# A change to a kernel

A Trainium2 kernel in Tile. Each change is traced through the code before it is run; then its result is given, and at the end why.

## The inputs

From the reference program:

~~~python
D_MODEL = 1024
BATCH = 1
SEQ = 512
DEPTH = 2
GRID_W = 64
CTX_LEN = 256
EPS = 1e-6
D_MIX = D_MODEL
A_WIDTH = D_MIX // 4
A_HEADS = 4
A_HEAD_DIM = A_WIDTH // A_HEADS
CHUNK = 128
B_WIDTH = D_MIX // 2
SSM_GROUP = 16
SSM_GROUPS = B_WIDTH // SSM_GROUP
SSM_STATE = 64
C_WIDTH = D_MIX - A_WIDTH - B_WIDTH
POOL_WINDOWS = (2, 4, 8, 16)
POOL_GROUP = C_WIDTH // len(POOL_WINDOWS)
D_IN = 2 * A_WIDTH + B_WIDTH + C_WIDTH
D_FF = ((-(-8 * D_MODEL // 3) + 255) // 256) * 256
kernel_name = "hybrid_gmlp_s5_pool_dit_prefix"
~~~

The reference program's inputs, by name, type and shape:

~~~text
x: float32 [1, 512, 1024]
c: float32 [1, 1024]
ctx: float32 [1, 256, 1024]
c_ctx: float32 [1024]
w_mod: float32 [2, 1024, 6144]
b_mod: float32 [2, 6144]
norm_mix_pre: float32 [2, 1024]
norm_mix_post: float32 [2, 1024]
norm_ffn_pre: float32 [2, 1024]
norm_ffn_post: float32 [2, 1024]
w_in: float32 [2, 1024, 1280]
w_out: float32 [2, 1024, 1024]
sgu_w: float32 [2, 4, 128, 128]
sgu_b: float32 [2, 4, 128]
ssm_lam_re: float32 [2, 2, 32, 64]
ssm_lam_im: float32 [2, 2, 32, 64]
ssm_log_dt: float32 [2, 2, 32]
ssm_b_re: float32 [2, 2, 32, 64, 16]
ssm_b_im: float32 [2, 2, 32, 64, 16]
ssm_c_re: float32 [2, 2, 32, 16, 64]
ssm_c_im: float32 [2, 2, 32, 16, 64]
ssm_d: float32 [2, 32, 16]
glu_w: float32 [2, 512, 512]
glu_b: float32 [2, 512]
pool_w: float32 [2, 4, 64, 64]
pool_scale: float32 [2, 256]
ffn_w_gate: float32 [2, 1024, 2816]
ffn_w_up: float32 [2, 1024, 2816]
ffn_w_down: float32 [2, 2816, 1024]
~~~

## The kernel

This version passes the check below. Parts that the changes do not touch are left out, as marked.

~~~python
import math
from contextlib import ExitStack
import numpy as np
import concourse.bass as bass
import concourse.tile as tile
from concourse import mybir
from concourse._compat import with_exitstack
F32 = mybir.dt.float32
F32R = mybir.dt.float32r
AF = mybir.ActivationFunctionType
ALU = mybir.AluOpType
D = 1024
SEQ = 512
CTX = 256
DEPTH = 2
D_IN = 1280
D_FF = 2816
NF = D_FF // 128
G = 32
EPS = 1e-6
POOL_WINDOWS = (2, 4, 8, 16)
NCH = 96
# ... lines 23 to 63 left out
def tile_backbone(ctx, tc, A, out, dbg=None):
    nc = tc.nc
    V, S, GP, PE = nc.vector, nc.scalar, nc.gpsimd, nc.tensor
    dma = nc.sync.dma_start
    PS = bass.MemoryType.PSUM
    cst = ctx.enter_context(tc.tile_pool(name="cst", bufs=1))
    big = ctx.enter_context(tc.tile_pool(name="big", bufs=5))
    wp = ctx.enter_context(tc.tile_pool(name="wp", bufs=2))
    q4p = ctx.enter_context(tc.tile_pool(name="q4p", bufs=8))
    sp = ctx.enter_context(tc.tile_pool(name="sp", bufs=1))
    pp = ctx.enter_context(tc.tile_pool(name="pp", bufs=4, space=PS))
    dr = ctx.enter_context(tc.tile_pool(name="dr", bufs=1, space=bass.MemoryType.DRAM))
    cnt = [0]
    def nm(s):
        cnt[0] += 1
        return f"{s}_{cnt[0]}"
    def q4(shape, dt=F32, s="q4"):
        return q4p.tile(shape, dt, tag="q4", name=nm(s))
# ... lines 82 to 90 stand in the diff
    def split(raw, hi, lo):
        S.copy(hi, raw)
        V.tensor_sub(lo, raw, hi)
    def wblock(src, shape):
        raw = wp.tile(shape, F32, tag="raw", name=nm("raw"), bufs=3)
        dma(raw, src)
        hi = wp.tile(shape, F32R, tag="whi", name=nm("whi"), bufs=2)
        lo = wp.tile(shape, F32R, tag="wlo", name=nm("wlo"), bufs=2)
        split(raw, hi, lo)
        return hi, lo
    def mm3(ps, lhi, llo, rhi, rlo, start, stop):
        PE.matmul(ps, lhi, rhi, start=start, stop=False, skip_group_check=True)
        PE.matmul(ps, lhi, rlo, start=False, stop=False, skip_group_check=True)
        PE.matmul(ps, llo, rhi, start=False, stop=stop, skip_group_check=True)
    def mm(ps, lhsT, rhs, start=True, stop=True, **k):
        PE.matmul(ps, lhsT, rhs, start=start, stop=stop, skip_group_check=True, **k)
    def bc(ap, shape):
        return ap.to_broadcast(shape)
    ident = cst.tile([128, 128], F32, name="ident")
    dma(ident, A["k_id"])
    rows = q4([16, 128], s="crows")
# ... lines 112 to 115 left out
    mask01 = cst.tile([128, 1, NCH], F32, name="mask01")
# ... lines 117 to 122 left out
    ps = aux()
    PE.transpose(ps[:, :16], rows, ident[:16, :16])
    S.activation(csil[:, :, 0], ps[:, 0:8], AF.Silu)
    S.activation(csil[:, :, 1], ps[:, 8:16], AF.Silu)
    vecT = cst.tile([128, 60], F32, name="vecT")
    cols = [cst.tile([128, 4, 2, 8], F32, name=f"cols{l}") for l in range(DEPTH)]
    def rsq(ss, n, scale):
        t = sp.tile([128, 4], F32, tag="rs1", name=nm("rs1"), bufs=4)
        r = sp.tile([128, 4], F32, tag="rs2", name=nm("rs2"), bufs=8)
# ... lines 132 to 139 stand in the diff
            mm(ps[32 * j:32 * j + 32, :256], bc(ident[0:1, 0:1], [1, 32]),
               bm[:, 256 * j:256 * j + 256], start=True, stop=False, tile_position=(0, 32 * j))
        for k in range(8):
            raw = wp.tile([128, 1024], F32, tag="raw", name=nm("wm"), bufs=3)
            dma(raw, A["w_mod"][l, k * 128:(k + 1) * 128, m * 1024:(m + 1) * 1024])
# ... lines 145 to 156 stand in the diff
        for r in range(2):
            o = cols[l][:, q, r, :].rearrange("p (j h) -> p h j", h=2)
            if npcol is None:
                V.tensor_copy(o, pv[:, :, :, r])
            else:
# ... lines 162 to 187 stand in the diff
        return ss[:, 0:1]
    def norm_tile(x, xn=None):
        if xn is None:
            xn = q4([128, 1024], s="xn")
        ss = sumsq(x, xn)
        r = rsq(ss, 1, 1.0 / D)
        V.tensor_scalar(xn, x, r[:, 0:1], None, op0=ALU.mult)
        return xn
    def to_hT(l, sub, pr, xns, hhi, hlo):
        lane = 1 if pr == 0 else 0
        for k2 in range(4):
            ps = aux()
            for kk in range(2):
                for i in range(2):
                    k = 2 * k2 + kk
                    PE.transpose(ps[:, 256 * kk + 128 * i:256 * kk + 128 * i + 128],
                                 xns[i][:, 128 * k:128 * k + 128], ident)
            for kk in range(2):
                k = 2 * k2 + kk
                h32 = sp.tile([128, 256], F32, tag="h32", name=nm("h32"), bufs=2)
                S.activation(h32, ps[:, 256 * kk:256 * kk + 256], AF.Identity,
                             scale=cols[l][:, 2 * sub, lane, k:k + 1],
                             bias=cols[l][:, 2 * sub + 1, lane, k:k + 1])
                o = (slice(None), k, slice(256 * pr, 256 * pr + 256))
                V.tensor_copy(hhi[o], h32)
                V.tensor_sub(hlo[o], h32, hhi[o])
    xd = {}
    ssm = {}
    def ssm_params():
        n = [0]
        def st(s=None):
            n[0] += 1
            return sp.tile([128, 64], F32, tag=f"pr{n[0]}", name=nm("pr"))
        ldt = sp.tile([128, 4], F32, tag="ldt", name="ldt")
        dma(ldt[:, 0:1], A["ssm_log_dt"].rearrange("l k (g o) -> (l k g) o", o=1))
        raw = q4([128, 8, 64], s="praw")
# ... lines 224 to 239 left out
        V.tensor_scalar(a, lre, dt, None, op0=ALU.mult)
        V.tensor_scalar(th, lim, dt, None, op0=ALU.mult)
        V.tensor_scalar(k, th, 1.0 / (2 * math.pi), MAGIC, op0=ALU.mult, op1=ALU.add)
        V.tensor_scalar(k, k, MAGIC, None, op0=ALU.subtract)
# ... lines 244 to 250 left out
        S.activation(sh, r, AF.Sin, scale=0.5)
# ... lines 252 to 255 left out
        V.tensor_scalar(E1, E1, 1.0, None, op0=ALU.subtract)
        h, u = W[:, 8], W[:, 9]
        V.tensor_scalar(h, a, 0.1, 1.0, op0=ALU.mult, op1=ALU.add)
# ... lines 259 to 263 left out
        V.tensor_scalar(u, u, 0.25, None, op0=ALU.is_lt)
# ... lines 265 to 267 left out
        V.tensor_scalar(ea, E1, 1.0, None, op0=ALU.add)
# ... lines 269 to 287 left out
        PT = cst.tile([128, 7, 2, G], F32, name="PT")
        for b0, b1 in ((0, 4), (4, 7)):
# ... lines 290 to 295 left out
            pv = ps[:, :128 * (b1 - b0)].rearrange("p (i l k g) -> p i l k g", l=2, k=2, g=G)
# ... lines 297 to 301 left out
        lam = {1: (PT[:, 0], PT[:, 1])}
        PW = cst.tile([128, 4, 2, G], F32, name="PW")
        UW = cst.tile([128, 7, 2, 2, G], F32, name="UW")
# ... lines 305 to 312 left out
        lam[2] = (PW[:, 0], PW[:, 1])
        lam[4] = (PW[:, 2], PW[:, 3])
        csq(lam[2], lam[1])
        csq(lam[4], lam[2])
# ... lines 317 to 319 left out
        up = [(UW[:, i, 0], UW[:, i, 1]) for i in range(7)]
        csq(up[0], (u4[:, 0], u4[:, 1]))
        for i in range(1, 7):
            csq(up[i], up[i - 1])
        r8 = PT[:, 6]
        for _ in range(3):
            V.tensor_mul(r8, r8, r8)
        ssm["lam"], ssm["q"], ssm["up"], ssm["r8"] = lam, (PT[:, 2], PT[:, 3]), up, r8
    def cmul(eng, o, a_, b_, t1, t2):
        eng.tensor_tensor(t1, a_[0], b_[0], op=ALU.mult)
        eng.tensor_tensor(t2, a_[1], b_[1], op=ALU.mult)
        eng.tensor_tensor(o[0], t1, t2, op=ALU.subtract)
        eng.tensor_tensor(t1, a_[0], b_[1], op=ALU.mult)
# ... lines 333 to 339 stand in the diff
        Bt, Ct = [], []
        for n_, s_ in enumerate(("re", "im")):
            b = bcl[:, n_].rearrange("p (g h) -> p g h", h=16)
            c = bcl[:, 2 + n_].rearrange("p (k q) -> p k q", k=2)
            for k in range(2):
                dma(b[64 * k:64 * k + 64], A[f"ssm_b_{s_}"][l, k, gs].rearrange("g p h -> p g h"))
                dma(c[:, k, :], A[f"ssm_c_{s_}"][l, k, gs].rearrange("g h p -> (g h) p"))
            Bt.append(b)
            Ct.append(c)
        def par(pair, n):
            return [bc(p[:, l, gs][:, :, None], [128, 8, n]) for p in pair]
        small = q4([128, 5, 8, 16], s="small")
# ... lines 352 to 424 stand in the diff
        K_ = dr.tile([8, 16, 240], F32, name=nm("Kd"))
# ... lines 426 to 447 stand in the diff
        dma(raw, A["sgu_w"][l].rearrange("h p q -> p h q"))
        ps = aux()
        for h in range(4):
            PE.transpose(ps[:, 128 * h:128 * h + 128], raw[:, h], ident)
        S.copy(wsT.rearrange("p h q -> p (h q)"), ps)
        pbd = cst.tile([128, 2, 128], F32, name=nm("pbd"), tag="pbd")
        V.memset(pbd, 0.0)
        for w in range(4):
# ... lines 456 to 463 stand in the diff
        bag = sp.tile([128, 4, 2], F32, tag="bag", name=nm("bag"), bufs=2)
        for h in range(4):
            V.bn_stats(bst[:, h], uv[:, 256 + 64 * h:256 + 64 * h + 64])
            V.bn_aggr(bag[:, h], bst[:, h])
        r = rsq(bag[:, :, 1], 4, 1.0)
        for h in range(4):
            V.tensor_scalar(vn[:, 64 * h:64 * h + 64], uv[:, 256 + 64 * h:256 + 64 * h + 64],
                            bag[:, h, 0:1], r[:, h:h + 1], op0=ALU.subtract, op1=ALU.mult)
        ps2 = aux()
        for h in range(4):
            mm(ps2[:, 64 * h:64 * h + 64], wsT[:, h], vn[:, 64 * h:64 * h + 64])
        for h in range(4):
            V.scalar_tensor_tensor(a_[:, 64 * h:64 * h + 64], ps2[:, 64 * h:64 * h + 64],
                                   vecT[:, 44 + 4 * l + h:45 + 4 * l + h], uv[:, 64 * h:64 * h + 64],
                                   op0=ALU.add, op1=ALU.mult)
        ps3 = aux()
        for j in range(2):
            PE.transpose(ps3[:, 128 * j:128 * j + 128], a_[:, 128 * j:128 * j + 128], ident)
        pv = ps3[:, :256].rearrange("p (j t) -> p j t", j=2)
        o = slice(128 * i, 128 * i + 128)
        S.copy(mac[:, 0, 0:2, o], pv)
        V.tensor_sub(mac[:, 1, 0:2, o], pv, mac[:, 0, 0:2, o])
    def pool_tail(l, m, n, o, pbd, mac):
        ps = aux()
        for pr in range(2):
            mm(ps[:, n * pr:n * pr + n], pbd[:, pr], m[:, n * pr:n * pr + n])
        for pr in range(2):
# ... lines 491 to 495 left out
    def mix_C_lat(l, pz, i, pbd, mac):
        q = q4([128, 1024], s="cmix")
        S.copy(q[:, 0:256], pz)
        ps = aux()
        for w in range(4):
            mm(ps[64 * (w % 2):64 * (w % 2) + 64, 128 * (w // 2):128 * (w // 2) + 128],
               q[:, 64 * w:64 * w + 64], poolL[:, w], tile_position=(0, 64 * (w % 2)))
        S.copy(q[:, 256:512], ps[:, :256])
        pool_tail(l, q[:, 256:512], 128, slice(128 * i, 128 * i + 128), pbd, mac)
    def mix_C_ctx(l, pzs, pbd, mac):
        q = q4([128, 1024], s="cmixc")
        pcs = []
        for kb in range(2):
            S.copy(q[:, 256 * kb:256 * kb + 256], pzs[kb])
            pc = q4([128, 4, 256], s="pc")
            dma(pc, A["k_pc"][kb])
            pcs.append(pc)
        ps = aux()
        for w in range(4):
            for kb in range(2):
                mm(ps[64 * (w % 2):64 * (w % 2) + 64, 256 * (w // 2):256 * (w // 2) + 256],
                   q[:, 256 * kb + 64 * w:256 * kb + 64 * w + 64], pcs[kb][:, w],
                   start=kb == 0, stop=kb == 1, tile_position=(0, 64 * (w % 2)))
# ... lines 519 to 537 stand in the diff
        U = sp.tile([128, 4, NCH], F32, tag="U", name=nm("U"), bufs=2)
        Ur = sp.tile([128, 4, NCH], F32, tag="Ur", name=nm("Ur"), bufs=1)
        S.copy(U, pv)
        S.copy(Ur[:, :, 0:32], pv[:, :, 31::-1])
        S.copy(Ur[:, :, 32:96], pv[:, :, 95:31:-1])
        Vp = []
        for i in range(2):
            ps = aux()
            vv = ps[:, :4 * NCH].rearrange("p (g c) -> p g c", g=4)
            for g in range(4):
                mm(vv[0:64, g], Et[:, 0, g, i], U[:, g], tile_position=(0, 0))
                mm(vv[64:128, g], Et[:, 1, g, i], Ur[:, g], tile_position=(0, 64))
            Vp.append(vv)
        return U, Vp, tab, Ft, Tw[0]
    def ssm_rot(l, bt, st, wk, lat_only):
        U, Vp, tab, Ft, T_ = st
        co, si = tab[:, 0], tab[:, 1]
# ... lines 555 to 564 left out
        V.tensor_tensor_scan(fl(Wr), fl(dec), fl(Wr), 0.0, op0=ALU.mult, op1=ALU.add)
        V.tensor_tensor_scan(fl(Wi), fl(dec), fl(Wi), 0.0, op0=ALU.mult, op1=ALU.add)
        Sr = sp.tile([128, 4, NCH], F32, tag="Sr", name=nm("Sr"), bufs=1)
        Si = sp.tile([128, 4, NCH], F32, tag="Si", name=nm("Si"), bufs=1)
# ... lines 569 to 582 left out
    def ssm_y(l, bt, st, SS, yq):
        U, Vp, tab, Ft, T_ = st
        Sr, Si = SS
        ps = aux()
        pv = ps.rearrange("p (g t h) -> p g t h", g=4, t=8)
        for g in range(4):
            o = ps[:96, 128 * g:128 * g + 128]
            mm(o, U[:, g], T_[:, 4 * (bt % 2) + g], start=True, stop=False)
            mm(o, Sr[:, g], Ft[:, 0, g], start=False, stop=False)
            mm(o, Si[:, g], Ft[:, 1, g], start=False, stop=True)
        S.activation(yq[:96, :, 4 * (bt % 2):4 * (bt % 2) + 4, :].rearrange("p t g h -> p g t h"),
# ... lines 594 to 600 stand in the diff
            oh = gT[:, 0, q, :].rearrange("p (c t) -> p t c", t=8)[:, 4 * hf:4 * hf + 4]
# ... lines 602 to 611 stand in the diff
        for k in range(0, 8, 2):
# ... lines 613 to 618 stand in the diff
        wk = [zslot[:, 4096 + 384 * i:4480 + 384 * i].rearrange("p (g c) -> p g c", g=4) for i in range(5)]
        for s in range(8):
            ps = acc()
# ... lines 622 to 631 stand in the diff
                hi, lo = wblock(w_in[:, k:k + 2, 0:512], [128, 2, 512])
                for kk in range(2):
                    for i in rnd:
                        o = slice(128 * i, 128 * i + 128)
# ... lines 636 to 642 stand in the diff
                if n % 2 == 0:
                    ps = acc()
                bk[i] = ps[:, 256 * (n % 2):256 * (n % 2) + 256]
            for k in range(0, 8, 4):
                hi, lo = wblock(w_in[:, k:k + 4, 1024:1280], [128, 4, 256])
                for kk in range(4):
                    for i in tiles:
                        o = slice(128 * i, 128 * i + 128)
                        mm3(bk[i], hhi[:, k + kk, o], hlo[:, k + kk, o], hi[:, kk], lo[:, kk],
                            k + kk == 0 and i % 2 == 0, k + kk == 7)
            if not lat_only:
# ... lines 654 to 673 stand in the diff
            filler(bt)
        mb = bigt([128, 2, 4, 768], F32R, "mb")
        tok0 = 256 if lat_only else 0
        nh = (768 - tok0) // 2
        glu = A["glu_w"][l].rearrange("(k p) c -> p k c", p=128)
        for mh in range(2):
            hi, lo = wblock(glu[:, :, 256 * mh:256 * mh + 256], [128, 4, 256])
            for mm_ in range(2):
                m = 2 * mh + mm_
                for h in range(2):
                    o = slice(tok0 + nh * h, tok0 + nh * h + nh)
                    ps = acc()
                    for k in range(4):
                        c_ = slice(128 * mm_, 128 * mm_ + 128)
                        mm3(ps[:, :nh], hi[:, k, c_], lo[:, k, c_], gT[:, 0, k, o], gT[:, 1, k, o],
                            k == 0, k == 3)
                    sg = q4([128, 2, 512], s="sg")
# ... lines 691 to 701 left out
    def residual(xt, halves, Gt, dst=None):
# ... lines 703 to 708 left out
        for h in range(2):
            c_ = slice(512 * h, 512 * h + 512)
            V.scalar_tensor_tensor(t[:, c_], halves[h], r[:, 0:1], Gt[:, c_], op0=ALU.mult, op1=ALU.mult)
        V.tensor_add(xt, xt, t)
        return t
    def out_proj(l, mac, mb, Gs):
        lat_only = l == DEPTH - 1
        tiles = list(range(2, 6)) if lat_only else list(range(6))
        w_out = A["w_out"][l].rearrange("(k p) c -> p k c", p=128)
        src = [(mac, 0), (mac, 1), (mb, 0), (mb, 1), (mb, 2), (mb, 3), (mac, 2), (mac, 3)]
        h2 = [bigt([128, 8, 768], F32R, "h2") for _ in range(2)]
        def run(rnd, h, pss):
            for k in range(0, 8, 2):
                hi, lo = wblock(w_out[:, k:k + 2, 512 * h:512 * h + 512], [128, 2, 512])
                for kk in range(2):
                    t_, c_ = src[k + kk]
                    for i in rnd:
                        o = slice(128 * i, 128 * i + 128)
                        mm3(pss[i], t_[:, 0, c_, o], t_[:, 1, c_, o], hi[:, kk], lo[:, kk],
                            k + kk == 0, k + kk == 7)
        pss = {i: (acc() if n < 4 else aux()) for n, i in enumerate(tiles)}
        run(tiles, 0, pss)
        m0 = {}
        mt = bigt([128, 6, 512], F32, "m0")
        for n, i in enumerate(tiles):
            m0[i] = mt[:, n]
            S.copy(m0[i], pss[i])
        half = len(tiles) // 2
        xns = {}
        for rnd in (tiles[:half], tiles[half:]):
            pss = {i: acc() for i in rnd}
            run(rnd, 1, pss)
            for i in rnd:
                xt = q4([128, 1024], s="xt")
                dma(xt, xd[i])
                t = residual(xt, (m0[i], pss[i]), Gs[1 if i < 2 else 0])
                xo = dr.tile([128, 1024], F32, name=nm("xd"))
                dma(xo, xt)
                xd[i] = xo
                xns[i] = norm_tile(xt, t)
# ... lines 749 to 760 stand in the diff
        wd = A["ffn_w_down"][l].rearrange("(f p) c -> p f c", p=128)
        act = [bigt([128, 8, 768], F32R, "act") for _ in range(2)]
        mt = bigt([128, 6, 1024], F32, "m")
# ... lines 764 to 769 stand in the diff
                pu = [acc() for _ in pieces]
                for whi, wlo, pb in ((ghi, glo, pg), (uhi, ulo, pu)):
                    for (o, n), ps in zip(pieces, pb):
                        for k in range(8):
                            mm3(ps[:, :n], whi[:, k], wlo[:, k], h2[0][:, k, o:o + n], h2[1][:, k, o:o + n],
                                k == 0, k == 7)
                for (o, n), p1, p2 in zip(pieces, pg, pu):
                    sg = q4([128, 512], s="fsg")
                    S.activation(sg[:, :n], p1[:, :n], AF.Silu)
                    V.tensor_mul(sg[:, :n], sg[:, :n], p2[:, :n])
                    S.copy(act[0][:, fl, o:o + n], sg[:, :n])
                    V.tensor_sub(act[1][:, fl, o:o + n], sg[:, :n], act[0][:, fl, o:o + n])
                filler(f)
            last = pi == 2
            def run(rnd, h, pss):
                for f in range(0, nf, 2):
                    hi, lo = wblock(wd[:, f0 + f:f0 + f + 2, 512 * h:512 * h + 512], [128, 2, 512])
                    for ff in range(2):
                        for i in rnd:
                            o = slice(128 * i, 128 * i + 128)
                            mm3(pss[i], act[0][:, f + ff, o], act[1][:, f + ff, o], hi[:, ff], lo[:, ff],
                                f + ff == 0, f + ff == nf - 1)
            def add(i, h, ps):
                d = mt[:, i, 512 * h:512 * h + 512]
                if pi == 0:
                    S.copy(d, ps)
                else:
                    V.tensor_add(d, d, ps)
# ... lines 798 to 804 stand in the diff
                for i in rnd:
                    add(i, h, pss[i])
                    if last and h == 1:
                        xt = q4([128, 1024], s="xt")
                        dma(xt, xd[i])
                        t = residual(xt, (mt[:, i, 0:512], mt[:, i, 512:1024]), Gs[1 if i < 2 else 0])
                        if lat_only:
                            dma(out[0, 128 * (i - 2):128 * (i - 2) + 128, :], xt)
                            continue
                        xo = dr.tile([128, 1024], F32, name=nm("xd"))
                        dma(xo, xt)
                        xd[i] = xo
                        dump(f"x1_{i}", xt)
                        xnn[i] = norm_tile(xt, t)
                        if i == 1:
                            hnext.extend(bigt([128, 8, 768], F32R, "h") for _ in range(2))
                        if i % 2 == 1:
                            to_hT(l + 1, 0, i // 2, (xnn[i - 1], xnn[i]), *hnext)
    xnn = {}
    hnext = []
    xts = {}
    vrow = q4([60, 128], s="vrow")
    for n_, r0, w in (("norm_mix_pre", 0, 16), ("norm_ffn_pre", 16, 16), ("glu_b", 32, 8),
                      ("pool_scale", 40, 4), ("sgu_b", 44, 8), ("ssm_d", 52, 8)):
        a_ = A[n_]
        if n_ == "sgu_b":
            s_ = a_.rearrange("l h q -> (l h) q")
        elif n_ == "ssm_d":
            s_ = a_.rearrange("l (b g) h -> (l b) (g h)", b=4)
        else:
            s_ = a_.rearrange("l (k p) -> (l k) p", p=128)
        dma(vrow[r0:r0 + w], s_)
    ps = aux()
    PE.transpose(ps[:, :60], vrow, ident[:60, :60])
    V.tensor_copy(vecT, ps[:, :60])
# ... lines 840 to 901 stand in the diff
        "ffn_w_gate", "ffn_w_up", "ffn_w_down"]
_OUTS = [((1, 512, 1024), "float32")]
def kernel(**inputs):
    import concourse.bacc as _bacc
    from concourse.bass_utils import run_bass_kernel_spmd as _run
    nc = _bacc.Bacc("TRN2", target_bir_lowering=False, num_devices=1)
    arrays, args = {}, {}
    named = {n: np.ascontiguousarray(inputs[n]) for n in _INS}
    named.update(host_consts())
# ... lines 911 to 915 left out
    for i, (shape, dtype) in enumerate(_OUTS):
        dt = mybir.dt.from_np(np.dtype(dtype))
        outs.append(nc.dram_tensor(f"out_{i}_dram", shape, dt, kind="ExternalOutput").ap())
# ... lines 919 to 922 left out
~~~

## The check

Each version is built for the chip and then run in the instruction-level simulator with its race detector on. The run must end, and the outputs must be finite and agree with the reference within bounds. A version can fail by a data race, a semaphore race, a deadlock, NaN or inf, wrong values, a read of memory that it has not written, or a refusal by the build. The simulator fills memory that was never written with NaN and refuses most reads of bytes that still belong to an earlier tile. Tile gives a tile its slot at its first write; tiles of one tag take their slots in the order in which the code first writes them, while other ready work may be reordered; a deadlock over slots is found when the kernel is built. The race detector takes semaphore waits and drains, with what follows from them, as order. Queue order serves between TensorE's matmuls and transposes, except in the row-tile case below; on another engine it does not order a compute instruction's write after an earlier compute instruction's read, whatever the distance. It also counts as data races, when nothing orders them, two engines on one PSUM bank and 32-partition quadrant, reads included; two matmuls from different row tiles of one tiling mode into one bank and quadrant; and two Pool instructions in which different Q7 cores both read or both write the same 16 partitions, the cores being counted from each operand's start partition. A wait on an engine's compute instruction covers its earlier compute instructions. Most reads of SBUF or PSUM bytes last written under another tensor's name are refused, padding included.

## Change 1, to the kernel above

~~~diff
--- before.py
+++ after.py
@@ -82,9 +82,13 @@
     def bigt(shape, dt, s="big"):
         return big.tile(shape, dt, tag="big", name=nm(s))
     def acc():
-        return pp.tile([128, 512], F32, tag="acc", bufs=4, name=nm("acc"))
+        return pp.tile([128, 512], F32, tag="acc", bufs=3, name=nm("acc"))
     def aux():
-        return pp.tile([128, 512], F32, tag="aux", bufs=4, name=nm("aux"))
+        return pp.tile([128, 512], F32, tag="aux", bufs=3, name=nm("aux"))
+    def prt():
+        return pp.tile([128, 512], F32, tag="pr", bufs=1, name=nm("pr"))
+    def mdt():
+        return pp.tile([128, 512], F32, tag="md", bufs=1, name=nm("md"))
     def dump(key, ap):
         if dbg is not None and key in dbg:
             dma(dbg[key], ap)
@@ -132,8 +136,8 @@
         GP.tensor_scalar(t[:, :n], ss, scale, EPS, op0=ALU.mult, op1=ALU.add)
         GP.tensor_tensor(r[:, :n], t[:, :n], bc(mhalf, [128, n]), op=ALU.pow)
         return r
-    def mod_rows(l, m):
-        ps = aux()
+    def mod_rows(l, m, res):
+        ps = mdt()
         bm = wp.tile([1, 1024], F32, tag="raw", name=nm("bm"), bufs=3)
         dma(bm, A["b_mod"][l:l + 1, m * 1024:(m + 1) * 1024])
         for j in range(4):
@@ -145,12 +149,16 @@
             for j in range(4):
                 mm(ps[32 * j:32 * j + 32, :256], csil[:, k, :], raw[:, 256 * j:256 * j + 256],
                    start=False, stop=k == 7, tile_position=(0, 32 * j))
+            if k % 2 == 1:
+                yield
         M = sp.tile([128, 256], F32, tag="M", name=nm("M"), bufs=2)
         S.copy(M, ps[:, :256])
-        return M
+        res.append(M)
     def mod_cols(l, m, q, npcol):
-        M = mod_rows(l, m)
-        ps = aux()
+        res = []
+        yield from mod_rows(l, m, res)
+        M = res[0]
+        ps = mdt()
         for h in range(2):
             PE.transpose(ps[:, 128 * h:128 * h + 128], M[:, 128 * h:128 * h + 128], ident)
         pv = ps[:, :256].rearrange("p (h j r) -> p h j r", h=2, j=4)
@@ -162,26 +170,29 @@
                 V.scalar_tensor_tensor(o, pv[:, :, :, r], 1.0,
                                        vecT[:, npcol:npcol + 8].rearrange("p (j h) -> p h j", h=2),
                                        op0=ALU.add, op1=ALU.mult)
-    def mod_G(l, m, which, lanes):
-        M = mod_rows(l, m)
-        npost = q4([1, 1024], s="npost")
-        dma(npost, A["norm_mix_post" if which == 0 else "norm_ffn_post"][l:l + 1, :])
+        yield
+    gd = {}
+    def mod_G(l, m):
+        res = []
+        yield from mod_rows(l, m, res)
+        g_ = dr.tile([2, 4, 256], F32, name=nm("gd"))
+        for r in range(2):
+            dma(g_[r], res[0][r:128:32, :])
+        gd[l, m] = g_
+        yield
+    def load_G(l, m, lanes):
+        nb = q4([128, 1024], s="nb")
+        w = A["norm_mix_post" if m == 2 else "norm_ffn_post"]
+        dma(nb, w[l:l + 1, :].to_broadcast([128, 1024]))
         Gs = {}
         for r in lanes:
             Gs[r] = q4([128, 1024], s="G")
-        for h in range(2):
-            for r in lanes:
-                ps = aux()
-                for jj in range(2):
-                    j = 2 * h + jj
-                    mm(ps[:, 256 * jj:256 * jj + 256], bc(ident[:, 32 * j + r:32 * j + r + 1], [128, 128]), M)
-                S.copy(Gs[r][:, 512 * h:512 * h + 512], ps)
-            ps = aux()
-            mm(ps, bc(ident[0:1, 0:1], [1, 128]), npost[:, 512 * h:512 * h + 512])
-            for r in lanes:
-                g = Gs[r][:, 512 * h:512 * h + 512]
-                V.tensor_mul(g, g, ps)
+            dma(Gs[r], gd[l, m][r:r + 1].rearrange("r j c -> r (j c)").to_broadcast([128, 1024]))
+            V.tensor_mul(Gs[r], Gs[r], nb)
         return Gs
+    def drain(g):
+        for _ in g:
+            pass
     def sumsq(x, junk):
         ss = sp.tile([128, 4], F32, tag="ss", name=nm("ss"), bufs=8)
         S.activation(junk, x, AF.Square, accum_out=ss[:, 0:1])
@@ -333,7 +344,7 @@
         eng.tensor_tensor(t2, a_[1], b_[0], op=ALU.mult)
         eng.tensor_tensor(o[1], t1, t2, op=ALU.add)
     Ed, Fd, Kd, Td = {}, {}, {}, {}
-    def ssm_block(l, blk, engX, engY, engT):
+    def ssm_block(l, blk):
         g0 = 8 * blk
         gs = slice(g0, g0 + 8)
         bcl = q4([128, 4, 128], s="bcl")
@@ -352,73 +363,81 @@
         bbar = (small[:, 0], small[:, 1])
         nbim = small[:, 2]
         Cc = (small[:, 3], small[:, 4])
-        tmpx = q4([128, 2, 8, 64], s="tmpx")
-        def tmps(t, n):
-            return t[:, 0, :, :n], t[:, 1, :, :n]
-        cmul(engX, bbar, (Bt[0], Bt[1]), par(ssm["q"], 16), *tmps(tmpx, 16))
+        tmp = q4([128, 2, 8, 64], s="tmp")
+        def tmps(n):
+            return tmp[:, 0, :, :n], tmp[:, 1, :, :n]
+        def sl(T, a_, b_):
+            return [t[:, :, a_:b_, :].rearrange("p g m h -> p g (m h)") for t in T]
+        def flat(t):
+            return t.rearrange("p g m h -> p (g m h)")
+        lam = ssm["lam"]
+        cmul(V, bbar, (Bt[0], Bt[1]), par(ssm["q"], 16), *tmps(16))
         V.tensor_scalar(nbim, bbar[1], -1.0, None, op0=ALU.mult)
-        ps = aux()
+        ps = prt()
         for i in range(2):
             PE.transpose(ps[:, 128 * i:128 * i + 128], bcl[:, 2 + i], ident)
-        for i in range(2):
-            S.copy(Cc[i], ps[:, 128 * i:128 * i + 128].rearrange("p (g h) -> p g h", h=16))
+        S.copy(small[:, 3:5], ps[:, :256].rearrange("p (i g h) -> p i g h", i=2, h=16))
         X = [q4([128, 8, 8, 16], s="X") for _ in range(2)]
         for i in range(2):
             S.copy(X[i][:, :, 0, :], bbar[i])
-        def sl(T, a_, b_):
-            return [t[:, :, a_:b_, :].rearrange("p g m h -> p g (m h)") for t in T]
-        lam = ssm["lam"]
-        cmul(engX, sl(X, 1, 2), sl(X, 0, 1), par(lam[1], 16), *tmps(tmpx, 16))
-        cmul(engX, sl(X, 2, 4), sl(X, 0, 2), par(lam[2], 32), *tmps(tmpx, 32))
-        cmul(engX, sl(X, 4, 8), sl(X, 0, 4), par(lam[4], 64), *tmps(tmpx, 64))
+        yield
+        cmul(V, sl(X, 1, 2), sl(X, 0, 1), par(lam[1], 16), *tmps(16))
+        cmul(V, sl(X, 2, 4), sl(X, 0, 2), par(lam[2], 32), *tmps(32))
+        yield
+        cmul(V, sl(X, 4, 8), sl(X, 0, 4), par(lam[4], 64), *tmps(64))
+        yield
+        Xr = [q4([128, 8, 8, 16], s="Xr") for _ in range(2)]
+        for i in range(2):
+            S.copy(Xr[i][0:64], X[i][0:64, :, ::-1, :])
         for hb in range(2):
-            bt = 2 * blk + hb
-            Et = q4([128, 2, 4, 2, 64], s="Et")
-            for i in range(2):
-                ps = aux()
-                for gg in range(4):
-                    PE.transpose(ps[:, 128 * gg:128 * gg + 128],
-                                 X[i][:, 4 * hb + gg].rearrange("p m h -> p (m h)"), ident)
-                S.copy(Et[:, :, :, i, :].rearrange("p k g q -> p g k q"),
-                       ps.rearrange("p (g k q) -> p g k q", g=4, k=2))
-            E_ = dr.tile([128, 2, 512], F32, name=nm("Ed"))
-            Ed[l, bt] = E_
-            for m in range(8):
-                dma(E_[16 * (7 - m):16 * (7 - m) + 16, 0], Et[16 * m:16 * m + 16, 0].rearrange("p g i q -> p (g i q)"))
-            dma(E_[:, 1], Et[:, 1].rearrange("p g i q -> p (g i q)"))
-        tmpy = q4([128, 2, 8, 64], s="tmpy")
+            Et = q4([128, 2, 512], s="Et")
+            for k, T in ((0, Xr), (1, X)):
+                rows = slice(64 * k, 64 * k + 64)
+                ps = prt()
+                for i in range(2):
+                    for gg in range(4):
+                        o = 64 * (2 * gg + i)
+                        PE.transpose(ps[:, o:o + 64],
+                                     T[i][rows, 4 * hb + gg].rearrange("p m h -> p (m h)"), ident[rows, rows])
+                S.copy(Et[:, k], ps)
+            E_ = dr.tile([128, 1024], F32, name=nm("Ed"))
+            Ed[l, 2 * blk + hb] = E_
+            dma(E_, Et.rearrange("p k c -> p (k c)"))
+        yield
         Y = [q4([128, 8, 8, 16], s="Y") for _ in range(2)]
-        cmul(engY, sl(Y, 0, 1), Cc, par(lam[1], 16), *tmps(tmpy, 16))
-        cmul(engY, sl(Y, 1, 2), sl(Y, 0, 1), par(lam[1], 16), *tmps(tmpy, 16))
-        cmul(engY, sl(Y, 2, 4), sl(Y, 0, 2), par(lam[2], 32), *tmps(tmpy, 32))
-        cmul(engY, sl(Y, 4, 8), sl(Y, 0, 4), par(lam[4], 64), *tmps(tmpy, 64))
+        cmul(V, sl(Y, 0, 1), Cc, par(lam[1], 16), *tmps(16))
+        cmul(V, sl(Y, 1, 2), sl(Y, 0, 1), par(lam[1], 16), *tmps(16))
+        cmul(V, sl(Y, 2, 4), sl(Y, 0, 2), par(lam[2], 32), *tmps(32))
+        yield
+        cmul(V, sl(Y, 4, 8), sl(Y, 0, 4), par(lam[4], 64), *tmps(64))
         Fb = [q4([128, 8, 8, 16], s="Fb") for _ in range(2)]
+        F_ = dr.tile([128, 2, 1024], F32, name=nm("Fd"))
+        Fd[l, blk] = F_
         for i in range(2):
             S.copy(Fb[i][64:128], Y[i][64:128, :, ::-1, :])
-        for hb in range(2):
-            bt = 2 * blk + hb
-            F_ = dr.tile([128, 2, 512], F32, name=nm("Fd"))
-            Fd[l, bt] = F_
-            for i in range(2):
-                dma(F_[0:64, i], Y[i][0:64, 4 * hb:4 * hb + 4].rearrange("p g m h -> p (g m h)"))
-                dma(F_[64:128, i], Fb[i][64:128, 4 * hb:4 * hb + 4].rearrange("p g m h -> p (g m h)"))
-        ps, psb = aux(), aux()
-        pf = ps[:, :256].rearrange("p (g c) -> p g c", g=2)
-        pb = psb[:, :224].rearrange("p (g c) -> p g c", g=2)
-        for j in range(4):
-            jr = slice(32 * j, 32 * j + 32)
-            g2 = slice(2 * j, 2 * j + 2)
-            for i in range(2):
-                lh = (bbar[0], nbim)[i][:, g2, :].rearrange("p g h -> p (g h)")
-                st = dict(start=i == 0, stop=i == 1)
-                mm(pf[jr, :, 0:16], lh, Cc[i][:, g2, :], start=i == 0, stop=False, tile_position=(0, 32 * j))
-                mm(pf[jr, :, 16:128], lh[0:64], Y[i][0:64, g2, 0:7, :].rearrange("p g m h -> p g (m h)"),
-                   start=False, stop=i == 1, tile_position=(0, 32 * j))
-                mm(pb[jr], lh[64:128], Fb[i][64:128, g2, 1:8, :].rearrange("p g m h -> p g (m h)"),
-                   tile_position=(64, 32 * j), **st)
+            dma(F_[0:64, i], flat(Y[i][0:64]))
+            dma(F_[64:128, i], flat(Fb[i][64:128]))
+        yield
         kl = q4([128, 2, 240], s="klag")
-        S.copy(kl[:, :, 112:240], pf)
-        S.copy(kl[:, :, 0:112], pb)
+        for half in range(2):
+            ps = prt()
+            n = (128, 112)[half]
+            pv = ps[:, :2 * n].rearrange("p (g c) -> p g c", g=2)
+            for j in range(4):
+                jr = slice(32 * j, 32 * j + 32)
+                g2 = slice(2 * j, 2 * j + 2)
+                for i in range(2):
+                    lh = (bbar[0], nbim)[i][:, g2, :].rearrange("p g h -> p (g h)")
+                    if half == 0:
+                        mm(pv[jr, :, 0:16], lh, Cc[i][:, g2, :], start=i == 0, stop=False,
+                           tile_position=(0, 32 * j))
+                        mm(pv[jr, :, 16:128], lh[0:64],
+                           Y[i][0:64, g2, 0:7, :].rearrange("p g m h -> p g (m h)"),
+                           start=False, stop=i == 1, tile_position=(0, 32 * j))
+                    else:
+                        mm(pv[jr], lh[64:128], Fb[i][64:128, g2, 1:8, :].rearrange("p g m h -> p g (m h)"),
+                           start=i == 0, stop=i == 1, tile_position=(64, 32 * j))
+            S.copy(kl[:, :, 112:240] if half == 0 else kl[:, :, 0:112], pv)
         dcol = 52 + 4 * l + blk
         V.scalar_tensor_tensor(kl[:, :, 112:128], dmask, vecT[:, dcol:dcol + 1], kl[:, :, 112:128],
                                op0=ALU.mult, op1=ALU.add)
@@ -426,22 +445,26 @@
         Kd[l, blk] = K_
         for g in range(8):
             dma(K_[g], kl[16 * g:16 * g + 16, g % 2, :])
+        yield
         Tt = [q4([128, 8, NCH], s="Tt") for _ in range(2)]
-        tmpt = q4([128, 2, 8, 64], s="tmpt")
         up = ssm["up"]
         V.memset(Tt[0][:, :, 0:1], 1.0)
         V.memset(Tt[1][:, :, 0:1], 0.0)
         n = 1
         for i in range(7):
             w = min(n, NCH - n)
-            cmul(engT, [t[:, :, n:n + w] for t in Tt], [t[:, :, 0:w] for t in Tt], par(up[i], w),
-                 *tmps(tmpt, w))
+            cmul(V, [t[:, :, n:n + w] for t in Tt], [t[:, :, 0:w] for t in Tt], par(up[i], w), *tmps(w))
             n += w
-        for hb in range(2):
-            T_ = dr.tile([128, 2, 4 * NCH], F32, name=nm("Td"))
-            Td[l, 2 * blk + hb] = T_
-            for i in range(2):
-                dma(T_[:, i], Tt[i][:, 4 * hb:4 * hb + 4].rearrange("p g c -> p (g c)"))
+            if i == 4:
+                yield
+        T_ = dr.tile([128, 2, 8 * NCH], F32, name=nm("Td"))
+        Td[l, blk] = T_
+        for i in range(2):
+            dma(T_[:, i], Tt[i].rearrange("p g c -> p (g c)"))
+        yield
+    def ssm_prep(l):
+        for blk in range(4):
+            yield from ssm_block(l, blk)
     def load_small(l):
         wsT = cst.tile([128, 4, 128], F32, name=nm("wsT"), tag="wsT")
         raw = q4([128, 4, 128], s="sgu")
@@ -456,8 +479,7 @@
             o = 64 * (w % 2)
             dma(pbd[o:o + 64, w // 2, o:o + 64], A["pool_w"][l, w])
         return wsT, pbd
-    def mix_A(l, ps, i, wsT, mac):
-        q = q4([128, 1024], s="amix")
+    def mix_A(l, ps, i, wsT, mac, q):
         uv, vn, a_ = q[:, 0:512], q[:, 512:768], q[:, 768:1024]
         S.activation(uv, ps, AF.Gelu_apprx_tanh)
         bst = sp.tile([128, 4, 6], F32, tag="bst", name=nm("bst"), bufs=2)
@@ -519,19 +541,20 @@
         S.copy(q[:, 512:1024], ps)
         pool_tail(l, q[:, 512:1024], 256, slice(0, 256), pbd, mac)
     def ssm_UV(l, bt, zB, Tw):
+        blk, hb = bt // 2, bt % 2
         Et = q4([128, 2, 4, 2, 64], s="E")
-        dma(Et.rearrange("p k g i q -> p k (g i q)"), Ed[l, bt])
-        if bt % 2 == 0:
+        dma(Et.rearrange("p k g i q -> p (k g i q)"), Ed[l, bt])
+        if hb == 0:
             T_ = q4([128, 8, 128], s="T")
             for s in range(8):
-                dma(T_[16 * s:16 * s + 16], Kd[l, bt // 2][:, :, 16 * (7 - s):16 * (7 - s) + 128]
+                dma(T_[16 * s:16 * s + 16], Kd[l, blk][:, :, 16 * (7 - s):16 * (7 - s) + 128]
                     .rearrange("g h c -> h g c"))
             Tw[0] = T_
         tab = q4([128, 2, 4, NCH], s="tab")
-        dma(tab.rearrange("p i g c -> p i (g c)"), Td[l, bt])
+        dma(tab.rearrange("p i g c -> p i (g c)"), Td[l, blk][:, :, 4 * NCH * hb:4 * NCH * hb + 4 * NCH])
         Ft = q4([128, 2, 4, 128], s="F")
-        dma(Ft.rearrange("p i g c -> p i (g c)"), Fd[l, bt])
-        ps = aux()
+        dma(Ft.rearrange("p i g c -> p i (g c)"), Fd[l, blk][:, :, 512 * hb:512 * hb + 512])
+        ps = prt()
         pv = ps[:, :4 * NCH].rearrange("p (g c) -> p g c", g=4)
         for g in range(4):
             PE.transpose(pv[:, g], zB[:96, 4 * bt + g], ident[:96, :96])
@@ -594,7 +617,7 @@
                      pv[:96], AF.Gelu_apprx_tanh)
     def ssm_gT(q, yq, gT):
         for hf in range(2):
-            ps = aux()
+            ps = prt()
             pv = ps[:, :4 * NCH].rearrange("p (t c) -> p t c", t=4)
             for tt in range(4):
                 PE.transpose(pv[:, tt], yq[:96, 4 * hf + tt].rearrange("p g h -> p (g h)"), ident[:96, :96])
@@ -602,10 +625,15 @@
             ol = gT[:, 1, q, :].rearrange("p (c t) -> p t c", t=8)[:, 4 * hf:4 * hf + 4]
             S.copy(oh, pv)
             V.tensor_sub(ol, pv, oh)
-    def mixing(l, hhi, hlo, filler):
-        lat_only = l == DEPTH - 1
-        tiles = range(2, 6) if lat_only else range(6)
-        nt = len(tiles)
+    bg = []
+    def bgstep(n):
+        while bg and n > 0:
+            try:
+                next(bg[0])
+                n -= 1
+            except StopIteration:
+                bg.pop(0)
+    def load_wB(l):
         w_in = A["w_in"][l].rearrange("(k p) c -> p k c", p=128)
         wbh = bigt([128, 8, 512], F32R, "wbh")
         wbl = bigt([128, 8, 512], F32R, "wbl")
@@ -613,6 +641,12 @@
             raw = wp.tile([128, 2, 512], F32, tag="raw", name=nm("raw"), bufs=3)
             dma(raw, w_in[:, k:k + 2, 512:1024])
             split(raw, wbh[:, k:k + 2], wbl[:, k:k + 2])
+        return wbh, wbl
+    def mixing(l, hhi, hlo, wbh, wbl, filler):
+        lat_only = l == DEPTH - 1
+        tiles = range(2, 6) if lat_only else range(6)
+        nt = len(tiles)
+        w_in = A["w_in"][l].rearrange("(k p) c -> p k c", p=128)
         wsT, pbd = load_small(l)
         zslot = bigt([128, 6144], F32, "zslot")
         zB = zslot[:, 0:4096].rearrange("p (g s h) -> p g s h", g=G, s=8)
@@ -622,10 +656,11 @@
             for k in range(8):
                 mm3(ps[:96], hhi[:, k, s:768:8], hlo[:, k, s:768:8], wbh[:, k], wbl[:, k], k == 0, k == 7)
             S.copy(zB[:96, :, s, :], ps[:96].rearrange("p (g h) -> p g h", h=16))
+            bgstep(2)
         zBf = zB.rearrange("p g s h -> p g (s h)")
         dump(f"zB{l}", zslot[:96, 0:4096])
         mac = bigt([128, 2, 4, 768], F32R, "mac")
-        gT = bigt([128, 2, 4, 768], F32R, "gT")
+        ast = bigt([128, 6, 1024], F32, "ast")
         def fill_A(rnd):
             pss = {i: acc() for i in rnd}
             for k in range(0, 8, 2):
@@ -636,7 +671,7 @@
                         mm3(pss[i], hhi[:, k + kk, o], hlo[:, k + kk, o], hi[:, kk], lo[:, kk],
                             k + kk == 0, k + kk == 7)
             for i in rnd:
-                mix_A(l, pss[i], i, wsT, mac)
+                mix_A(l, pss[i], i, wsT, mac, ast[:, i])
         def fill_C():
             bk = {}
             for n, i in enumerate(tiles):
@@ -654,20 +689,29 @@
                 mix_C_ctx(l, [bk[0], bk[1]], pbd, mac)
             for i in range(2, 6):
                 mix_C_lat(l, bk[i], i, pbd, mac)
-        fills = [lambda: fill_A(range(2, 6)), fill_C]
-        if not lat_only:
-            fills.insert(1, lambda: fill_A(range(0, 2)))
+        if lat_only:
+            fills = [lambda: fill_A((2, 3)), lambda: fill_A((4, 5)), fill_C]
+        else:
+            fill_A(range(3))
+            bgstep(6)
+            fill_A(range(3, 6))
+            bgstep(6)
+            fill_C()
+            bgstep(100)
+            fills = []
         Tw = [None]
         st = ssm_UV(l, 0, zBf, Tw)
-        yq = None
+        yq = gT = None
         for bt in range(8):
-            if bt in (0, 2, 4) and fills:
+            if fills:
                 fills.pop(0)()
             SS = ssm_rot(l, bt, st, wk, lat_only)
             nst = ssm_UV(l, bt + 1, zBf, Tw) if bt < 7 else None
             if bt % 2 == 0:
                 yq = q4([128, 8, 8, 16], s="yq")
             ssm_y(l, bt, st, SS, yq)
+            if bt == 1:
+                gT = bigt([128, 2, 4, 768], F32R, "gT")
             if bt % 2 == 1:
                 ssm_gT(bt // 2, yq, gT)
             st = nst
@@ -749,12 +793,11 @@
                 if i % 2 == 1:
                     to_hT(l, 1, i // 2, (xns[i - 1], xns[i]), *h2)
         return h2
-    def ffn(l, h2, filler, Gs_f):
+    def ffn(l, h2, filler):
         lat_only = l == DEPTH - 1
         tiles = list(range(2, 6)) if lat_only else list(range(6))
         nt = len(tiles)
         tok0 = 256 if lat_only else 0
-        pieces = [(256, 512)] if lat_only else [(0, 384), (384, 384)]
         parts = [(0, 8), (8, 8), (16, 6)]
         wg = A["ffn_w_gate"][l].rearrange("(k p) c -> p k c", p=128)
         wu = A["ffn_w_up"][l].rearrange("(k p) c -> p k c", p=128)
@@ -764,6 +807,10 @@
         for pi, (f0, nf) in enumerate(parts):
             for f in range(f0, f0 + nf):
                 fl = f - f0
+                if not lat_only:
+                    pieces = [(0, 512), (512, 256)]
+                else:
+                    pieces = [(256, 256), (512, 256)] if f < 2 else [(256, 512)]
                 ghi, glo = wblock(wg[:, :, 128 * f:128 * f + 128], [128, 8, 128])
                 uhi, ulo = wblock(wu[:, :, 128 * f:128 * f + 128], [128, 8, 128])
                 pg = [acc() for _ in pieces]
@@ -798,7 +845,7 @@
             rounds = [(tiles, 0), (tiles, 1)]
             if last:
                 rounds = [(tiles, 0), (tiles[:nt // 2], 1), (tiles[nt // 2:], 1)]
-                Gs = Gs_f()
+                Gs = load_G(l, 5, (0,) if lat_only else (0, 1))
             for rnd, h in rounds:
                 pss = {i: (acc() if n < 4 else aux()) for n, i in enumerate(rnd)}
                 run(rnd, h, pss)
@@ -840,62 +887,71 @@
     dma(dmask, A["k_dm"])
     dma(mask01, A["k_m01"][:, None, :])
     dma(poolL, A["k_pl"])
-    ssm_params()
     hh = [bigt([128, 8, 768], F32R, "h") for _ in range(2)]
-    mod_cols(0, 0, 1, None)
-    mod_cols(0, 1, 0, 0)
+    xns = bigt([128, 6, 1024], F32, "xns")
     erc = q4([128, 2, 512], s="erc")
     ert, ect = erc[0:8, 0], erc[:, 1]
     dma(ert, A["k_er"])
     dma(ect, A["k_ec"])
+    for i in range(6):
+        xt = q4([128, 1024], s="xt")
+        if i < 2:
+            dma(xt, A["ctx"][0, 128 * i:128 * i + 128, :])
+            xd[i] = A["ctx"][0, 128 * i:128 * i + 128, :]
+        else:
+            t = i - 2
+            dma(xt, A["x"][0, 128 * t:128 * t + 128, :])
+            ps = aux()
+            for hf in range(2):
+                mm(ps[64 * hf:64 * hf + 64], bc(ident[0:8, 2 * t + hf:2 * t + hf + 1], [8, 64]), ert,
+                   tile_position=(0, 64 * hf))
+            V.tensor_add(xt[:, 0:512], xt[:, 0:512], ps)
+            V.tensor_add(xt[:, 512:1024], xt[:, 512:1024], ect)
+            xo = dr.tile([128, 1024], F32, name=nm("xd"))
+            dma(xo, xt)
+            xd[i] = xo
+        norm_tile(xt, xns[:, i])
+    drain(mod_cols(0, 0, 1, None))
+    drain(mod_cols(0, 1, 0, 0))
+    ssm_params()
+    wB = load_wB(0)
     for pr in range(3):
-        xns = []
-        for i in (2 * pr, 2 * pr + 1):
-            xt = q4([128, 1024], s="xt")
-            if pr == 0:
-                dma(xt, A["ctx"][0, 128 * i:128 * i + 128, :])
-                xd[i] = A["ctx"][0, 128 * i:128 * i + 128, :]
-            else:
-                t = i - 2
-                dma(xt, A["x"][0, 128 * t:128 * t + 128, :])
-                ps = aux()
-                for hf in range(2):
-                    mm(ps[64 * hf:64 * hf + 64], bc(ident[0:8, 2 * t + hf:2 * t + hf + 1], [8, 64]), ert,
-                       tile_position=(0, 64 * hf))
-                V.tensor_add(xt[:, 0:512], xt[:, 0:512], ps)
-                V.tensor_add(xt[:, 512:1024], xt[:, 512:1024], ect)
-                xo = dr.tile([128, 1024], F32, name=nm("xd"))
-                dma(xo, xt)
-                xd[i] = xo
-            xns.append(norm_tile(xt))
-        to_hT(0, 0, pr, xns, *hh)
-    for blk in range(4):
-        ssm_block(0, blk, V, GP, GP)
+        to_hT(0, 0, pr, (xns[:, 2 * pr], xns[:, 2 * pr + 1]), *hh)
+    bg.append(ssm_prep(0))
+    bgstep(2)
     dump("hhi", hh[0].rearrange("p k t -> p (k t)").bitcast(F32))
     dump("hlo", hh[1].rearrange("p k t -> p (k t)").bitcast(F32))
     for l in range(DEPTH):
         lat_only = l == DEPTH - 1
         lanes = (0,) if lat_only else (0, 1)
-        G1 = {}
+        mods = [mod_cols(0, 3, 3, None), mod_cols(0, 4, 2, 16), mod_G(0, 2)] if l == 0 else []
         def mfill(bt):
-            if bt == 4:
-                mod_cols(l, 3, 3, None)
-            if bt == 5:
-                mod_cols(l, 4, 2, 16 + 8 * l)
-            if bt == 7:
-                G1.update(mod_G(l, 2, 0, lanes))
-        mac, mb = mixing(l, hh[0], hh[1], mfill)
-        h2 = out_proj(l, mac, mb, G1)
+            if mods and bt in (1, 3, 5):
+                drain(mods.pop(0))
+        mac, mb = mixing(l, hh[0], hh[1], *wB, mfill)
+        h2 = out_proj(l, mac, mb, load_G(l, 2, lanes))
+        if l == 0:
+            bg.append(mod_G(0, 5))
+            prep = ssm_prep(1)
+            mods2 = [mod_cols(1, 0, 1, None), mod_cols(1, 1, 0, 8), mod_cols(1, 3, 3, None),
+                     mod_cols(1, 4, 2, 24), mod_G(1, 2), mod_G(1, 5)]
+            def both():
+                for g in mods2:
+                    for _ in g:
+                        next(prep, None)
+                        yield
+                for _ in prep:
+                    yield
+            bg.append(both())
         def filler(f):
-            if l == 0:
-                if f in (3, 7, 11, 15):
-                    ssm_block(1, (f - 3) // 4, GP, GP, GP)
-                if f == 18:
-                    mod_cols(1, 0, 1, None)
-                if f == 20:
-                    mod_cols(1, 1, 0, 8)
-        ffn(l, h2, filler, lambda: mod_G(l, 5, 1, lanes))
-        hh = hnext
+            if f >= 1:
+                bgstep(2)
+            if f == NF - 1:
+                bgstep(1000)
+        ffn(l, h2, filler)
+        if l == 0:
+            hh = hnext
+            wB = load_wB(1)
 _INS = ["x", "c", "ctx", "c_ctx", "w_mod", "b_mod", "norm_mix_pre", "norm_mix_post", "norm_ffn_pre",
         "norm_ffn_post", "w_in", "w_out", "sgu_w", "sgu_b", "ssm_lam_re", "ssm_lam_im", "ssm_log_dt",
         "ssm_b_re", "ssm_b_im", "ssm_c_re", "ssm_c_im", "ssm_d", "glu_w", "glu_b", "pool_w", "pool_scale",
~~~

### Trace

1. Hunks, in order.
- PSUM: tags `acc` and `aux` go from 4 slots to 3; new tags `pr` and `md` get 1 each. Total 8 banks.
- `mod_rows` and `mod_cols` become generators on `mdt()`.
- `mod_G` writes DRAM tile `gd[l, m]`; `load_G` reads it back with broadcast DMAs into q4 tiles.
- `ssm_block` becomes a generator, all on V, with one `tmp`, `prt()` banks, `Xr`, and merged DRAM tiles Fd/Td.
- `mix_A` takes its scratch from `ast`, a big tile.
- `ssm_UV` and `ssm_gT` use `prt()` and new slices.
- `load_wB` is split out of `mixing`; `bgstep` is added; fills run in rounds of 3 or 2; `gT` is allocated at bt 1.
- `ffn`: `pieces` per f, and `load_G` in the last part.
- The tail: `xns` is a big tile, with new ordering and fillers.

2. PSUM space. Each tile is [128, 512] fp32, 2 KiB, one bank. 3 + 3 + 1 + 1 = 8 banks, and the Trainium skill gives 8 banks per partition. It fits. What matters now is every place that holds several `acc` tiles open.

3. Holders of `acc` in `mixing`. The zB loop opens one per s and S.copy frees it. `fill_A(range(3))` and `fill_A(range(3, 6))` open three each; with lat_only it is two. `fill_C` allocates one per two tiles, so three for six. The glu loop holds one or a few, with readers partly in left-out lines. These fit three slots.

4. `acc` in the `ffn` gate/up stage. `pg` has 2 tiles and `pu` has 2, so 4 for 3 slots. Does `pu[1]` wait on something behind it? It needs the slot of `pg[0]`, whose only reader is `S.activation(sg[:, :n], p1[:, :n], AF.Silu)`. That needs only the finished `pg[0]` matmuls and a q4 slot. The uhi block is loaded already and does not gate that read. This stage can proceed.

5. `acc` in `out_proj`. The diff has no hunk over its first half; the printed line stands:
`pss = {i: (acc() if n < 4 else aux()) for n, i in enumerate(tiles)}`.
For l = 0, tiles is 0..5, so n = 0,1,2,3 take `acc` and n = 4,5 take `aux`. Four `acc` tiles against `bufs=3`. Are all four open at once? `run(tiles, 0, pss)` has k outermost and i innermost:
- k = 0, kk = 0: i = 0, 1, 2 write acc tiles a0, a1, a2 and take the three slots. i = 3 makes the first write of a3, which needs a slot.
- a0 is released after `S.copy(m0[i], pss[i])`, which reads it after its last matmul, at k + kk == 7.

Could other ready work get a0 to k + kk == 7 while a3 waits? The matmuls of a0 for later k need weight blocks. `wblock` gives `whi` and `wlo` 2 slots each. k = 0 takes slot 0, k = 2 takes slot 1. k = 4 needs the k = 0 block released. That block is read by the a3 matmuls at kk = 0 and kk = 1 (`mm3(pss[i], ..., hi[:, kk], lo[:, kk], ...)`), which cannot run until a3 has a slot.

So: a3 waits for a0's copy; a0's copy waits for the k = 6 block; that waits on the k = 4 block's turn and the k = 2 block's release; the k = 4 block waits for the k = 0 block; the k = 0 block waits for a3. A closed cycle that no reordering opens, because each link is a slot or a data dependency.

6. Is something else able to lend a slot? Slots go by tag: `aux`, `pr` and `md` do not serve `acc`. The shape of a3 is a whole bank. Earlier `acc` tiles (glu) can only delay matters. For l = 1 the four tiles 2..5 also all take `acc`, the same cycle.

7. The same expression in `ffn`: `pss = {i: (acc() if n < 4 else aux()) for n, i in enumerate(rnd)}` with rnd = tiles, six at l = 0. f runs in steps of 2 over nf = 8, four blocks against two slots. The same cycle again, later in program order. The last-part rounds of three fit.

8. Earlier trouble in the big tag, 5 slots? Order of first writes: xns, wbh, wbl, hh0, hh1 fill five. zslot takes the slot of xns after the third `to_hT`. ast and mac take the slots of wbh and wbl after the s loop; gT and mb take two of the three slots of ast, hh0 and hh1, ast being finished after `fill_A` and hh0 and hh1 after fill_C. At `out_proj`: mac, mb, two h2, m0 is five, with gT, ast and zslot finished. That closes.

9. q4, 8 slots, in `ssm_block`: at the Et stage small, tmp, two X, two Xr and Et are alive, seven, with bcl finished. At the K stage small, tmp, two Y, two Fb and kl, seven. Interleaved users such as `cmix` take the eighth. Tight, and any failure here would be of the same kind, a slot cycle.

10. `prt` with one bank: the Xr transposes (rows 0–63) and X transposes (rows 64–127) use separate tiles in sequence, with `S.copy(Et[:, k], ps)` between them, so row tiles do not meet in the bank. In the klag part the copy of half 0 precedes half 1. Both orders come from the slot release.

11. `gd`: (0, 2) is drained at bt 5 before `load_G(l, 2, lanes)`; (0, 5), (1, 2) and (1, 5) finish by `bgstep(1000)` at f = NF − 1 of layer 0, before `load_G(l, 5, ...)` is called. Each is written before it is read. DMA source `res[0][r:128:32, :]` steps dim 0 only.

12. Weighing. New operands are in legal memories as far as the printed lines show, and no data race precedes. The four `acc` tiles held over the whole contraction in `out_proj`, against three slots and two weight slots, form a cycle on every schedule, and slot cycles are found while building, before any simulated value. Forecast: deadlock at build.

Verdict before the run: it deadlocks (chance of passing: 4 in 100).

### Result

The version deadlocked.

~~~text
DeadlockException: Deadlock detected!
Tile Sr_1410_10055 (needed by I-10057, InstMemset from kernel.py::593) is waiting for a slot of tag 'Sr' of pool 'sp' (bufs=1); all of that tag's slots are held by Sr_1372_9841.
Tile Si_1411_10056 (needed by I-10059, InstMemset from kernel.py::593) is waiting for a slot of tag 'Si' of pool 'sp' (bufs=1); all of that tag's slots are held by Si_1373_9842.
Tile whi_521_3523 (needed by I-3525, InstTensorCopy from kernel.py::96) is waiting for a slot of tag 'whi' of pool 'wp' (bufs=2); all of that tag's slots are held by whi_515_3439, whi_518_3481.
Tile acc_511_3434 (needed by I-3452, InstMatmult from kernel.py::106) is waiting for a slot of tag 'acc' of pool 'pp' (bufs=3); all of that tag's slots are held by acc_508_3431, acc_509_3432, acc_510_3433.
Tile raw_533_3639 (needed by I-3640, InstDMACopy from kernel.py::100) is waiting for a slot of tag 'raw' of pool 'wp' (bufs=3); all of that tag's slots are held by raw_520_3521, raw_523_3563, raw_530_3615.
If the tiles on a line above must be live at the same time, raise bufs= for their tag or give some of them another tag.
  line 975, in kernel: with tile.TileContext(nc) as tc:
~~~

## Trying a fix

Steps 5 and 7 found this fault. Here acc_511 waits behind acc_508 to acc_510, and whi_521 behind whi_515 and whi_518. The raw_533 line and the early Sr and Si memsets are followers. Both unchanged `n < 4` splits must become three acc and up to three aux.

~~~diff
--- before.py
+++ after.py
@@ -771,5 +771,5 @@
                         mm3(pss[i], t_[:, 0, c_, o], t_[:, 1, c_, o], hi[:, kk], lo[:, kk],
                             k + kk == 0, k + kk == 7)
-        pss = {i: (acc() if n < 4 else aux()) for n, i in enumerate(tiles)}
+        pss = {i: (acc() if n < 3 else aux()) for n, i in enumerate(tiles)}
         run(tiles, 0, pss)
         m0 = {}
@@ -848,5 +848,5 @@
                 Gs = load_G(l, 5, (0,) if lat_only else (0, 1))
             for rnd, h in rounds:
-                pss = {i: (acc() if n < 4 else aux()) for n, i in enumerate(rnd)}
+                pss = {i: (acc() if n < 3 else aux()) for n, i in enumerate(rnd)}
                 run(rnd, h, pss)
                 for i in rnd:
~~~

Six open sums now take exactly three acc and three aux slots, and four take three and one, so every weight block can be consumed and released. PSUM stays at eight banks. No other aux tile has to live through these contractions, since the background work uses pr and md. The q4 and big tags remain tight, and numerical faults could still be hidden behind the build failure, but the counts favour a pass. Chance of passing: 77 in 100.

The patched version passed the check.

The run confirms the three-and-three split for the build and this check; the patched version was not run on a chip. The patch cures the fault for the check and adds no order beyond slot reuse. "must become" is too strong: rounds of three tiles would break the cycle too. It gives up one spare `aux` slot during these contractions. The `ffn` hunk was not tested alone, so its need is not proven.

## Why change 1 failed

A slot returns only after its tile's last access, a read or a write; for the `acc` tiles here that is the `S.copy` that reads them. When tiles stay open across a contraction, all of them need slots before the weight blocks run out of theirs. The rule comes from the code and the message. Before the change `bufs=4` protected both `n < 4` lines: four tiles took `acc`, and the other two took two of four `aux` slots.

On a chip. The build stops while the instructions are being ordered, so no program exists and nothing reaches a chip.

The trace in hindsight. Step 5 decided it, on links that hold. Step 7's second site, in `ffn`, is real by the code but was not reached alone, since `out_proj` comes first; the patched version repairs it too.

Step 9 is false in "Interleaved users such as `cmix` take the eighth". Before layer 0's `fill_C`, 2 + 16 + 6 + 6 = 30 yields have been asked for at nine per block, so the fourth block stands at its third yield with `small`, `tmp` and two `X`: four tiles. `mix_C_ctx` then takes three, its `q` and two `pc`.

Step 3's "one or a few" for the glu loop rested on left-out lines. The patched version's pass settles the slot doubts of steps 3, 4, 8 and 9 for this check.

To carry over. When a tag's `bufs` is lowered, check every place that opens several of its tiles together, including constants such as `n < 4` in unchanged functions. Where the tiles stay open across a loop, check whether the weight blocks can rotate before the last tile gets its slot.
